# A change to a kernel

A Trainium2 kernel in raw Bass. Each change is traced through the code before it is run; then its result is given, and at the end why.

## The inputs

From the reference program:

~~~python
D_MODEL = 1024
BATCH = 1
SEQ = 512
DEPTH = 1
DEC_BATCH = 8
DEC_SEQ = 16
PAST_LEN = 512
CHUNK = 64
N_MEM = 256
EPS = 1e-6
GDN_HEADS = 4
GDN_DK = 128
GDN_DV = 128
GDN_CONV = 4
GDN_QK = GDN_HEADS * GDN_DK
GDN_V = GDN_HEADS * GDN_DV
GDN_CONV_DIM = 2 * GDN_QK + GDN_V
SC_DIM = 256
SC_GROUPS = 4
SC_CONV = 3
SB_HEADS = 4
SB_DH = 64
SB_W = SB_HEADS * SB_DH
SB_BLOCK = 128
D_MIX = GDN_V + SC_DIM + SB_W
IN_SIZES = (GDN_QK, GDN_QK, GDN_V, GDN_V, GDN_HEADS, GDN_HEADS,
            SC_DIM, SC_DIM, SC_DIM, SB_W, SB_W, SB_W)
D_IN = 2 * GDN_QK + 2 * GDN_V + 2 * GDN_HEADS + 3 * SC_DIM + 3 * SB_W
MEM_HEADS = 4
MEM_DH = 128
MEM_W = MEM_HEADS * MEM_DH
D_FF = 2816
FFN_CONV = 3
kernel_name = "hybrid_streaming_encoder_step"
F32 = jnp.float32
~~~

The reference program's inputs, by name, type and shape:

~~~text
x_prompt: float32 [1, 512, 1024]
x_sample: float32 [8, 16, 1024]
mem_prompt: float32 [1, 256, 1024]
state_gdn: float32 [1, 8, 4, 128, 128]
cache_gdn_conv: float32 [1, 8, 3, 1536]
cache_sc_conv: float32 [1, 8, 2, 256]
cache_sb_k: float32 [1, 8, 512, 4, 64]
cache_sb_v: float32 [1, 8, 512, 4, 64]
cache_mem_k: float32 [1, 8, 256, 4, 128]
cache_mem_v: float32 [1, 8, 256, 4, 128]
cache_ffn_conv: float32 [1, 8, 2, 2816]
norm_mix_g: float32 [1, 1024]
w_in: float32 [1, 1024, 3592]
gdn_conv_w: float32 [1, 4, 1536]
gdn_A_log: float32 [1, 4]
gdn_dt_bias: float32 [1, 4]
gdn_norm_g: float32 [1, 128]
sc_conv_w: float32 [1, 3, 256]
sc_norm_g: float32 [1, 256]
sb_norm_g: float32 [1, 256]
w_mix_out: float32 [1, 1024, 1024]
norm_mem_g: float32 [1, 1024]
mem_in_norm_g: float32 [1, 1024]
w_mq: float32 [1, 1024, 512]
w_mk: float32 [1, 1024, 512]
w_mv: float32 [1, 1024, 512]
mq_norm_g: float32 [1, 128]
mk_norm_g: float32 [1, 128]
w_mo: float32 [1, 512, 1024]
norm_ffn_g: float32 [1, 1024]
w_gate: float32 [1, 1024, 2816]
w_up: float32 [1, 1024, 2816]
ffn_conv_w: float32 [1, 3, 2816]
w_down: float32 [1, 2816, 1024]
~~~

## The kernel

This version passes the check below. Parts that the changes do not touch are left out, as marked.

~~~python
import concourse.bass as bass
from concourse import mybir
from contextlib import ExitStack
F32 = mybir.dt.float32
F32R = mybir.dt.float32r
ALU = mybir.AluOpType
ACT = mybir.ActivationFunctionType
AX = mybir.AxisListType
P = 128
D_MODEL, SEQ, DEC_BATCH, DEC_SEQ, PAST_LEN = 1024, 512, 8, 16, 512
KD = D_MODEL // P
TOK = SEQ + DEC_BATCH * DEC_SEQ
PT = SEQ // P
NT = TOK // P
HALF = TOK // 2
N_MEM, EPS = 256, 1e-6
HEADS, DK = 4, 128
GDN_DIM = 3 * HEADS * DK
SC_DIM, SB_W, SB_DH = 256, 256, 64
D_IN = 3592
D_FF = 2816
FT = D_FF // P
# ... lines 23 to 25 left out
PAD = 3
NEG = -1.0e30
RING = 6
BLK = 2048
LEVELS = 7
SAMPLE_LEVELS = 4
ARENA = 16512
R0 = ARENA
R1 = R0 + NT * D_MODEL * 4
R2 = R1 + 2 * KD * TOK * 4
R3 = R2 + 6 * BLK * 4
R5 = R3 + FT * TOK * 4
def hybrid_step(nc, A, O):
    ctx = ExitStack()
    with ctx:
        at_r5 = [R5]
        def at(name, shape, offset, dt=F32):
            return nc.alloc_sbuf_tensor_at(name, shape, dt, offset=offset)
# ... lines 44 to 54 left out
        xres = at("xres", [P, NT, D_MODEL], R0)
# ... lines 56 to 61 left out
        hhi = at("hhi", [P, KD, TOK], R1, F32R)
        hlo = at("hlo", [P, KD, TOK], R1 + KD * TOK * 4, F32R)
# ... lines 64 to 68 left out
        qkD = at("qkD", [P, NT, HEADS, P], R1 + 10240)
        LT = at("LT", [P, NT, HEADS, P], R1 + 20480)
# ... lines 71 to 83 stand in the diff
        whi = [at(f"whi{n}", [P, BLK], R2 + BLK * 4 * (2 + n), F32R) for n in range(2)]
        wlo = [at(f"wlo{n}", [P, BLK], R2 + BLK * 4 * (4 + n), F32R) for n in range(2)]
# ... lines 86 to 91 left out
        xn = [at(f"xn{n}", [P, D_MODEL], R3 + 8192 + 4096 * n) for n in range(2)]
        junk = at("junk", [P, D_MODEL], R3 + 16384)
# ... lines 94 to 98 left out
        omhi = at("omhi", [P, HEADS, TOK], R3 + 10240, F32R)
        omlo = at("omlo", [P, HEADS, TOK], R3 + 20480, F32R)
        gmem = at("gmem", [P, D_MODEL], R3 + 30720)
        xn2 = [at(f"xn2{n}", [P, D_MODEL], R3 + 34816 + 4096 * n) for n in range(2)]
        junk2 = at("junk2", [P, D_MODEL], R3 + 43008)
# ... lines 104 to 110 stand in the diff
        yc = keep("yc", [P, 2, TOK])
# ... lines 112 to 117 stand in the diff
        up16 = keep("up16", [P, P])
        same16 = keep("same16", [P, P])
# ... lines 120 to 126 left out
        w8hi = keep("w8hi", [P, KD, 8], F32R)
        w8lo = keep("w8lo", [P, KD, 8], F32R)
# ... lines 129 to 137 left out
        stat = keep("stat", [P, 3, 40])
        mstat = keep("mstat", [P, 4, NT, HEADS])
        gba = keep("gba", [P, NT, 8])
# ... lines 141 to 152 left out
        qbl = at("qbl", [P, 2, DEC_BATCH, 32], R0 + 15456)
# ... lines 154 to 161 stand in the diff
        assert R5 + 3296 + D_FF * 4 <= R5 + 15360
        bank = [ctx.enter_context(nc.psum_tensor(f"bank{b}", [P, 512], F32)) for b in range(8)]
        bank_full = [sem(f"bank_full{b}") for b in range(8)]
        bank_free = [sem(f"bank_free{b}") for b in range(8)]
        w_loaded = [sem(f"w_loaded{n}") for n in range(2)]
        s = {n: sem(n) for n in (
            "consts", "small_loaded", "x_loaded0", "x_loaded1", "rstd_ready", "xn_ready", "h_hi_ready",
            "w_hi_ready", "w_lo_ready", "w8_ready", "kstep", "conv_done", "silu_done", "sq_ready", "rinv_ready",
            "l2_done", "gates", "gates_act", "rhs_ready", "dif_ready", "dt_ready", "dtu_ready", "small_exp",
# ... lines 171 to 177 stand in the diff
            return t[:, :, :].rearrange("p a b -> p (a b)")
        def quad(b):
            return bank[b][:, :].rearrange("p (a b) -> p a b", a=4)
# ... lines 181 to 194 left out
        ends = {}
        def filled(eng, key):
            b, n = use[key]
            eng.wait_ge(bank_full[b], n)
            return b
        def evacuated(eng, key):
            b, n = use[key]
            eng.wait_ge(bank_free[b], n)
        def passed(eng, key):
            kind, what = ends[key]
            if kind == "bank":
                filled(eng, what)
            else:
                eng.wait_ge(s["kstep"], what)
        blocks = []
        def cols(w, c0, n=256):
# ... lines 211 to 218 left out
        B_MV = [rows(A["w_mv"], k, 4, 0) for k in (0, 4)]
        B_OUT = [[rows(A["w_mix_out"], k, 4, 512 * h) for k in (0, 4)] for h in range(2)]
        B_MQ = [cols(A["w_mq"], 256 * n) for n in range(2)]
        B_MO = [[rows(A["w_mo"], 0, 4, 512 * h)] for h in range(2)]
# ... lines 223 to 225 left out
        def wv(t, i):
            _, nk, n = blocks[i]
            return t[i % 2][:, 0:nk * n].rearrange("p (k c) -> p k c", k=nk)
# ... lines 229 to 242 left out
        SB_ITEMS = [("p", h, i) for h in range(HEADS) for i in range(PT)] + [("s", p, None) for p in range(4)]
# ... lines 244 to 247 left out
        def _(pe):
            T = nc.tensor
            def take(key, long=False):
                if long:
                    b = RING + ring_at[1] % 2
                    ring_at[1] += 1
                else:
                    b = ring_at[0] % RING
                    ring_at[0] += 1
                turns[b] += 1
                use[key] = (b, turns[b])
                if turns[b] > 1:
                    pe.wait_ge(bank_free[b], turns[b] - 1)
                return b
            def done(ins, key):
                ins.then_inc(bank_full[use[key][0]], 1)
            def step(ins, key):
                ins.then_inc(s["kstep"], 1)
                ksteps[0] += 1
                ends[key] = ("k", ksteps[0])
# ... lines 268 to 284 left out
            def down(name, half, blks, left, tiles, ready=None):
# ... lines 286 to 289 left out
                for i in blks:
                    pe.wait_ge(s["w_lo_ready"], i + 1)
                    wh, wl = wv(whi, i), wv(wlo, i)
                    for kk in range(blocks[i][1]):
# ... lines 294 to 303 left out
                        if k < nk - 1:
                            step(ins, (name, half, k))
                        else:
# ... lines 307 to 312 stand in the diff
                    b = take((kind, n, g))
                    for j in range(4):
                        ins = T.transpose(bank[b][:, j * P:(j + 1) * P], src[:, (4 * g + j) * P:(4 * g + j + 1) * P],
                                          ident[:, :])
                    done(ins, (kind, n, g))
# ... lines 318 to 325 left out
            for n in range(2 + NT):
                turn_rows("norm1", n, xn[n % 2], n + 1)
            for n in range(2, 2 + NT):
# ... lines 329 to 345 stand in the diff
                    b = take(("l2", c, h))
                    done(T.matmul(bank[b][:, 0:HALF], ones[:, :], sqA[c % 2][:, h * HALF:(h + 1) * HALF],
# ... lines 348 to 353 left out
            for hp in range(2):
                for g, ts in enumerate(((0, 1, 2, 3), (4,))):
                    b = take(("kT", hp, g))
                    for j, t in enumerate(ts):
                        ins = T.transpose(bank[b][:, j * P:(j + 1) * P], ckv[:, t, hp * P:(hp + 1) * P], ident[:, :])
# ... lines 359 to 365 stand in the diff
                for j in range(4):
                    ins = T.transpose(bank[b][0:27, j * P:(j + 1) * P], cst[:, 4 * g + j, :], ident[:, :])
                done(ins, ("strow", g))
            b = take(("strow", 3))
# ... lines 370 to 375 stand in the diff
                for h in range(HEADS):
# ... lines 377 to 381 left out
            def scores(n):
                kind, x, i = SB_ITEMS[n]
# ... lines 384 to 595 left out
            for f in range(8):
                pe.wait_ge(s["sqf_ready"], f + 1)
                for h in range(2):
                    b = take(("gn", f, h))
# ... lines 600 to 609 stand in the diff
            for n in range(2):
# ... lines 611 to 618 left out
            def mem_scores(i):
                for g in range(2):
                    b = take(("ms", i, g))
                    for j in range(2):
                        h = 2 * g + j
                        ins = T.matmul(bank[b][:, j * N_MEM:(j + 1) * N_MEM], qm[:, h, i * P:(i + 1) * P], memkT[:, h, :],
                                       start=True, stop=True)
                    done(ins, ("ms", i, g))
            def mem_probs(i):
                pe.wait_ge(s["prob_ready"], i + 1)
                for g in range(2):
                    b = take(("pT", i, g))
                    for j in range(4):
                        h, nb = 2 * g + j // 2, j % 2
                        ins = T.transpose(bank[b][:, j * P:(j + 1) * P], probs[i % 2][:, h, nb * P:(nb + 1) * P],
                                          ident[:, :])
                    done(ins, ("pT", i, g))
            def mem_values(i):
                for g in range(2):
                    evacuated(pe, ("pT", i, g))
                b = take(("om", i))
                for h in range(HEADS):
                    for nb in range(2):
# ... lines 642 to 677 stand in the diff
                b = take(("ms", PT, g))
                for j in range(2):
                    for nb in range(2):
# ... lines 681 to 709 stand in the diff
                ins = T.transpose(bank[b][:, 16 * j:16 * j + 16], frow[:, j * P:(j + 1) * P], ident[0:16, 0:16])
# ... lines 711 to 731 left out
        def _(sp):
# ... lines 733 to 756 left out
            for col, name in ((0, "sb_k"), (256, "sb_v")):
                D(O["p_" + name].rearrange("(t p) c -> p t c", p=P), ckv[:, 0:PT, col:col + 256]).then_inc(s["out_sb"], 16)
                D(O["s_" + name], ckv[:, PT, col:col + 256]).then_inc(s["out_sb"], 16)
# ... lines 760 to 762 left out
            def load_v(bt):
                D(vraw[bt % 4][:, :, :], A["cache_sb_v"][bt].rearrange("(j p) c -> p j c", p=P))\
# ... lines 765 to 783 stand in the diff
                    load_k(4 + 2 * x + b2)
# ... lines 785 to 789 left out
            for bt in range(DEC_BATCH):
                D(stS[:, bt, :, :], A["state_gdn"][bt].rearrange("h k v -> k h v")).then_inc(s["st_loaded"], 16)
            evacuated(sp, ("dS", PT - 1))
            D(O["p_gdn_state"].rearrange("h k v -> k h v"), stP[:, :, :]).then_inc(s["out_pstate"], 16)
# ... lines 794 to 796 left out
            for bt in range(DEC_BATCH):
                D(O["s_gdn_state"][bt].rearrange("h k v -> k h v"), stS[:, bt, :, :]).then_inc(s["out_sstate"], 16)
            sp.wait_ge(s["ylo_ready"], 8)
            D(xres[:, 0:PT, :], A["x_prompt"].rearrange("(t p) c -> p t c", p=P)).then_inc(s["xres_loaded"], 16)
            D(xres[:, PT, :], A["x_sample"]).then_inc(s["xres_loaded"], 16)
            D(gmem[:, :], A["norm_mem_g"].partition_broadcast(P)).then_inc(s["gm_loaded"], 16)
            D(frow[0:16, :], A["cache_ffn_conv"].rearrange("b t c -> (b t) c")).then_inc(s["f_loaded"], 16)
            with nc.allow_non_contiguous_dma(reason="a few weights of one element per partition"):
                for k in range(3):
# ... lines 806 to 826 stand in the diff
                evacuated(sp, ("frow", g))
            D(O["p_ffn_conv"], fsrow[0:2, :]).then_inc(s["out_frows"], 16)
            D(O["s_ffn_conv"], fsrow[2:18, :]).then_inc(s["out_frows"], 16)
            for i in range(B_DN[1][0] + 2, NB):
                load_w(i)
            for t in range(NT):
# ... lines 833 to 835 left out
                D(dst, xres[:, t, :]).then_inc(s["out_y"], 16)
# ... lines 837 to 843 left out
            def link(ins):
                chain[0] += 1
                ins.then_inc(s["pool_chain"], 1)
                pool.wait_ge(s["pool_chain"], chain[0])
# ... lines 848 to 942 left out
        def _(act_e):
# ... lines 944 to 946 left out
            def link(ins):
                chain[0] += 1
                ins.then_inc(s["act_chain"], 1)
                e.wait_ge(s["act_chain"], chain[0])
            def cut_hi(i):
                e.wait_ge(w_loaded[i % 2], 16 * (i // 2 + 1))
                if i >= 2:
                    passed(e, i - 2)
                V(wv(whi, i), wv(wraw, i), ACT.Copy).then_inc(s["w_hi_ready"], 1)
            def rstd(col, n=1, width=D_MODEL):
                link(V(stat[:, 1, col:col + n], stat[:, 0, col:col + n], ACT.Ln, bias=epsc[:, :], scale=1.0 / width))
                V(stat[:, 2, col:col + n], stat[:, 1, col:col + n], ACT.Exp, scale=-0.5).then_inc(s["rstd_ready"], 1)
            def hi_part(kind, n, dst):
                for g in range(2):
                    b = filled(e, (kind, n, g))
                    V(dst[:, 4 * g:4 * g + 4], quad(b), ACT.Copy).then_inc(s["h_hi_ready"], 1)
# ... lines 963 to 997 left out
            for n in range(12):
# ... lines 999 to 1005 left out
                for c in range(2):
                    ct = 2 * n + c
                    keys = [(("in", n), c, h) for h in range(2)]
                    if ct < 12:
                        if ct >= 2:
                            e.wait_ge(s["conv_done"], ct - 1)
# ... lines 1012 to 1014 left out
                    elif n not in (10,):
# ... lines 1016 to 1018 left out
                        fn = ACT.Silu if n < 8 else ACT.Copy
# ... lines 1020 to 1026 stand in the diff
            link(V(gtmp[:, 1], gtmp[:, 1], ACT.Exp, scale=-1.0))
            V(gtmp[:, 1], gtmp[:, 1], ACT.Ln, bias=ones[:, 0:1])
            V(nA[:, :], nA[:, :], ACT.Exp).then_inc(s["gates_act"], 1)
            cut_hi(13)
            for t in range(NT):
# ... lines 1032 to 1034 left out
                V(ckv[:, t, :], bank[b][:, :], ACT.Copy).then_inc(bank_free[b], 1)
# ... lines 1036 to 1043 left out
            for t in range(2):
                b = filled(e, ("mk", 0, t))
                for h in range(HEADS):
                    ins = V(junk_mk[:, h, :], bank[b][:, h * P:(h + 1) * P], ACT.Square,
                            accum_out=stat[:, 0, 17 + 4 * t + h:18 + 4 * t + h])
# ... lines 1049 to 1051 left out
            for t in range(2):
                b = filled(e, ("mv", 0, t))
                V(memv[:, t, :], bank[b][:, :], ACT.Copy).then_inc(bank_free[b], 1)
            cut_hi(18)
            cut_hi(19)
# ... lines 1057 to 1063 stand in the diff
                if kind == "s":
                    for b2 in range(2):
                        bt = 2 * x + b2
                        for hp in range(2):
# ... lines 1068 to 1073 left out
                            V(kTs[b2][:, hp, :], bank[b][:, :], ACT.Copy).then_inc(bank_free[b], 1)
# ... lines 1075 to 1141 left out
            for f in range(8):
# ... lines 1143 to 1153 left out
                if f >= 1:
                    e.wait_ge(s["y_ready"], f)
# ... lines 1156 to 1173 stand in the diff
                        b = filled(e, (("mq", n), c, h))
                        V(qm[:, 2 * n + c, h * HALF:(h + 1) * HALF], bank[b][:, 0:HALF], ACT.Copy)\
# ... lines 1176 to 1188 left out
            def soft(i):
                e.wait_ge(s["max_ready"], i + 1)
                if i >= 2:
                    filled(e, ("pT", i - 2, 1))
                for h in range(HEADS):
                    b = filled(e, ("ms", i, h // 2)) if h % 2 == 0 else b
                    ins = V(probs[i % 2][:, h, :], bank[b][:, (h % 2) * N_MEM:(h % 2 + 1) * N_MEM], ACT.Exp,
                            bias=mstat[:, 1, i, h:h + 1], scale=mscale, accum_out=mstat[:, 2, i, h:h + 1])
                    if h % 2:
                        ins.then_inc(bank_free[b], 1)
            def prob_turned(i):
                if i >= 2:
                    filled(e, ("om", i - 2))
                for g in range(2):
                    b = filled(e, ("pT", i, g))
                    V(probT[i % 2][:, 2 * g:2 * g + 2, :, :].rearrange("p h n t -> p (h n t)"), bank[b][:, :], ACT.Copy)\
                        .then_inc(bank_free[b], 1)
# ... lines 1206 to 1232 stand in the diff
                    if ct >= 2:
                        e.wait_ge(s["ffn_conv"], ct - 1)
                    to_conv(ct, [(("gate", j), c, h) for h in range(2)])
                cut_hi(28 + 2 * j)
                for c in range(2):
                    ct = 2 * j + c
                    e.wait_ge(s["ffn_conv"], ct + 1)
                    V(act[:, ct, :], act[:, ct, :], ACT.Silu).then_inc(s["ffn_silu"], 1)
# ... lines 1241 to 1258 left out
        def _(dve):
            V = nc.vector
            chain = [0]
            def link(ins):
                chain[0] += 1
                ins.then_inc(s["dve_chain"], 1)
                dve.wait_ge(s["dve_chain"], chain[0])
# ... lines 1266 to 1270 left out
            def lo_part(kind, n, hi, lo):
                for g in range(2):
                    lo_part.count += 1
                    dve.wait_ge(s["h_hi_ready"], lo_part.count)
                    b, _ = use[(kind, n, g)]
                    V.tensor_tensor(lo[:, 4 * g:4 * g + 4], quad(b), hi[:, 4 * g:4 * g + 4].bitcast(F32), ALU.subtract)\
                        .then_inc(bank_free[b], 1)
# ... lines 1278 to 1289 left out
            def conv(t, out, w, taps, state, npads):
# ... lines 1291 to 1296 left out
                for k in range(taps):
# ... lines 1298 to 1306 left out
                    if k < taps - 1:
                        link(ins)
# ... lines 1309 to 1315 stand in the diff
                evacuated(dve, keys[0])
                evacuated(dve, keys[1])
                conv(t, qkvz[:, ct, :], gcw[:, ct, :], 4, cst[:, ct, :], 3).then_inc(s["conv_done"], 1)
# ... lines 1319 to 1348 left out
            for c in range(8):
                unit(c)
                if c + 2 < 8:
                    square(c + 2)
# ... lines 1353 to 1361 stand in the diff
            link(V.tensor_scalar(gtmp[:, 0], gtmp[:, 0], 1.0, None, ALU.add))
# ... lines 1363 to 1365 left out
            V.scalar_tensor_tensor(out=gdec[:, :, :], in0=gtmp[:, 2], scalar=-1.0, in1=spread(nA[:, :], 1, [P, NT, HEADS]),
                                   op0=ALU.mult, op1=ALU.mult).then_inc(s["gates"], 1)
            for t in range(2):
                dve.wait_ge(s["rstd_ready"], 2 + NT + t + 1)
# ... lines 1370 to 1375 left out
            for g in range(3):
                b = filled(dve, ("strow", g))
# ... lines 1378 to 1385 stand in the diff
                for h in range(2):
# ... lines 1387 to 1392 left out
            for n in range(NI):
                kind, x, i = SB_ITEMS[n]
# ... lines 1395 to 1484 left out
            for f in range(8):
# ... lines 1486 to 1490 left out
                    ins = V.tensor_tensor(mixed(f), mixed(f), qkvz[:, 12 + f, :], ALU.mult)
# ... lines 1492 to 1519 stand in the diff
                if h >= 2:
# ... lines 1521 to 1524 left out
            for h in range(HEADS):
                dve.wait_ge(s["qr_ready"], h + 1)
                V.scalar_tensor_tensor(out=qm[:, h, :], in0=qm[:, h, :], scalar=gmq[:, :], in1=rM[h % 2][:, :],
                                       op0=ALU.mult, op1=ALU.mult).then_inc(s["qm_ready"], 1)
# ... lines 1529 to 1541 stand in the diff
                for h in range(HEADS):
                    ins = V.tensor_scalar(probs[i % 2][:, h, :], probs[i % 2][:, h, :], mstat[:, 3, i, h:h + 1], None, ALU.mult)
                ins.then_inc(s["prob_ready"], 1)
            def om_part(i):
                dve.wait_ge(s["om_hi"], i + 1)
# ... lines 1547 to 1571 stand in the diff
            evacuated(dve, ("cacheF", 0))
            for j in range(FT // 2):
                for c in range(2):
                    ct = 2 * j + c
# ... lines 1576 to 1579 left out
                    conv(t, act[:, ct, :], fcw[:, ct, :], 3, fcst[:, ct, :], 2).then_inc(s["ffn_conv"], 1)
                for c in range(2):
                    ct = 2 * j + c
                    dve.wait_ge(s["ffn_silu"], ct + 1)
                    for h in range(2):
                        b = filled(dve, (("up", j), c, h))
                        hs = slice(h * HALF, (h + 1) * HALF)
                        V.tensor_tensor(act[:, ct, hs], act[:, ct, hs], bank[b][:, 0:HALF], ALU.mult).then_inc(bank_free[b], 1)
            def act_lo(n):
                half, k = divmod(n, FT)
                dve.wait_ge(s["ahi_ready"], n + 1)
                V.tensor_tensor(hlo[:, n % KD, :], act[:, k, :], hhi[:, n % KD, :].bitcast(F32), ALU.subtract)\
# ... lines 1592 to 1605 stand in the diff
        "w_mv", "mq_norm_g", "mk_norm_g", "w_mo", "norm_ffn_g", "w_gate", "w_up", "ffn_conv_w", "w_down"]
# ... lines 1607 to 1623 left out
    arrays, A, O = {}, {}, {}
# ... lines 1625 to 1628 left out
        A[name] = nc.dram_tensor(f"in_{name}", a.shape, F32, kind="ExternalInput").ap()
    for name, shape, _ in _OUTS:
        O[name] = nc.dram_tensor(f"out_{name}", shape, F32, kind="ExternalOutput").ap()
# ... lines 1632 to 1634 left out
~~~

## The check

Each version is built for the chip and then run in the instruction-level simulator with its race detector on. The run must end, and the outputs must be finite and agree with the reference within bounds. A version can fail by a data race, a semaphore race, a deadlock, NaN or inf, wrong values, a read of memory that it has not written, or a refusal by the build. The simulator fills memory that was never written with NaN and refuses most reads of bytes that still belong to an earlier tile. The race detector takes semaphore waits and drains, with what follows from them, as order. Queue order serves between TensorE's matmuls and transposes, except in the row-tile case below; on another engine it does not order a compute instruction's write after an earlier compute instruction's read, whatever the distance. It also counts as data races, when nothing orders them, two engines on one PSUM bank and 32-partition quadrant, reads included; two matmuls from different row tiles of one tiling mode into one bank and quadrant; and two Pool instructions in which different Q7 cores both read or both write the same 16 partitions, the cores being counted from each operand's start partition. A wait on an engine's compute instruction covers its earlier compute instructions. Most reads of SBUF or PSUM bytes last written under another tensor's name are refused, padding included.

## Change 1, to the kernel above

~~~diff
--- before.py
+++ after.py
@@ -71,13 +71,15 @@
         XY = at("XY", [P, NT, HEADS, P], R1 + 30720)
         stS = at("stS", [P, DEC_BATCH, HEADS, P], R1 + 20480)
         stP = at("stP", [P, HEADS, P], R1 + 20480 + 16384)
-        mkraw = [at(f"mkraw{n}", [P, 2, 512], R1 + 4096 * n) for n in range(2)]
+        mkraw = [at(f"mkraw{n}", [P, 2, 512], R1 + 4096 * n) for n in range(DEC_BATCH)]
+        kmT = [at(f"kmT{n}", [P, HEADS, N_MEM], R1 + 4096 * (DEC_BATCH + n)) for n in range(2)]
         mkout = at("mkout", [P, 2, 512], R1 + 36864)
         vmask = [at(f"vmask{n}", [P, DEC_BATCH, P], R0 + 4096 * n) for n in range(2)]
         sqG = [at(f"sqG{n}", [P, TOK], R0 + 2560 * n) for n in range(2)]
         rG = [at(f"rG{n}", [P, TOK], R0 + 5120 + 2560 * n) for n in range(2)]
         sqA = [at(f"sqA{n}", [P, TOK], R5 + 2560 * n) for n in range(2)]
         rA = [at(f"rA{n}", [P, TOK], R5 + 5120 + 2560 * n) for n in range(2)]
+        gT = at("gT", [8, TOK], R5 + 5120)
         sqM = [at(f"sqM{n}", [P, TOK], R3 + 30720 + 2560 * n) for n in range(2)]
         rM = [at(f"rM{n}", [P, TOK], R3 + 35840 + 2560 * n) for n in range(2)]
         wraw = [at(f"wraw{n}", [P, BLK], R2 + BLK * 4 * n) for n in range(2)]
@@ -104,7 +106,6 @@
         gffn = at("gffn", [P, D_MODEL], R3 + 47104)
         probs = [at(f"probs{n}", [P, HEADS, N_MEM], R3 + 30720 + 4096 * n) for n in range(2)]
         probT = [at(f"probT{n}", [P, HEADS, 2, P], R3 + 38912 + 4096 * n) for n in range(2)]
-        kmT = at("kmT", [P, HEADS, N_MEM], R3 + 47104)
         stsb = at("stsb", [P, 2, HEADS, P], R3 + 51200)
         act = at("act", [P, FT, TOK], R3)
         ckv = keep("ckv", [P, NT, 512])
@@ -112,6 +113,8 @@
         memkT = keep("memkT", [P, HEADS, N_MEM])
         memv = keep("memv", [P, 2, 512])
         cb = [keep(f"cb{n}", [P, 672]) for n in range(2)]
+        xn3 = [at(f"xn3{n}", [P, D_MODEL], at_r5[0] - 2 * 2688 - 4096 * (2 - n)) for n in range(2)]
+        junk3 = at("junk3", [P, D_MODEL], at_r5[0] - 2 * 2688)
         ident = keep("ident", [P, P])
         ones = keep("ones", [P, P])
         uptri = keep("uptri", [P, P])
@@ -154,8 +157,8 @@
         fcw = at("fcw", [P, FT, 3], R5)
         cacheF = at("cacheF", [P, FT, 16], R5 + 288)
         fcst = at("fcst", [P, FT, 18], R5 + 1696)
-        strow = at("strow", [27, GDN_DIM], R0 + 0)
-        scsrow = at("scsrow", [18, SC_DIM], R0 + 6144)
+        strow = at("strow", [27, GDN_DIM], R1 + 24576)
+        scsrow = at("scsrow", [18, SC_DIM], R1 + 24576 + 6144)
         frow = at("frow", [16, D_FF], R5 + 3296)
         fsrow = at("fsrow", [18, D_FF], R5 + 3296)
         assert at_r5[0] <= 229344, at_r5[0]
@@ -171,7 +174,7 @@
             "lt_ready", "xt0_ready", "lm_ready", "kd_ready", "vc_loaded0", "vc_loaded1", "vc_loaded2", "vc_loaded3", "kc_loaded0", "kc_loaded1", "kc_loaded2",
             "kc_loaded3", "A_ready", "q_blocks", "st_loaded", "vm_ready", "sqf_ready", "rf_ready", "y_ready",
             "yhi_ready", "ylo_ready", "xres_loaded", "gm_loaded", "f_loaded", "qsq_ready", "qr_ready", "qm_ready",
-            "max_ready", "prob_ready", "mc_loaded0", "mc_loaded1", "om_hi", "ffn_conv", "ffn_silu", "ahi_ready",
+            "max_ready", "prob_ready", *[f"mc_loaded{n}" for n in range(DEC_BATCH)], "om_hi", "ffn_conv", "ffn_silu", "ahi_ready",
             "alo_ready", "out_sb", "out_mk", "out_mv", "out_rows", "out_frows", "out_pstate", "out_sstate",
             "out_y", "dve_chain", "act_chain", "pool_chain")}
         def flat(t):
@@ -307,6 +310,24 @@
                             ends[(name, half, k)] = ("bank", keys[-1])
                         k += 1
                     ends[i] = ends[(name, half, k - 1)]
+            def rows_tile(name, half, blks, left, t):
+                b = take((name, half, t))
+                k, tt = 0, slice(t * P, (t + 1) * P)
+                nk = sum(blocks[i][1] for i in blks)
+                for i in blks:
+                    if t == 0:
+                        pe.wait_ge(s["w_lo_ready"], i + 1)
+                    wh, wl = wv(whi, i), wv(wlo, i)
+                    for kk in range(blocks[i][1]):
+                        hi, lo = left(half, k)
+                        T.matmul(bank[b][:, :], hi[:, tt], wh[:, kk, :], start=(k == 0), stop=False)
+                        T.matmul(bank[b][:, :], hi[:, tt], wl[:, kk, :], start=False, stop=False)
+                        ins = T.matmul(bank[b][:, :], lo[:, tt], wh[:, kk, :], start=False, stop=(k == nk - 1))
+                        k += 1
+                done(ins, (name, half, t))
+                if t == NT - 1:
+                    for i in blks:
+                        ends[i] = ("bank", (name, half, t))
             def turn_rows(kind, n, src, ready):
                 pe.wait_ge(s["xn_ready"], ready)
                 for g in range(2):
@@ -329,17 +350,23 @@
                 for g in range(2):
                     evacuated(pe, ("norm1", n, g))
             pe.wait_ge(s["w8_ready"], 2)
-            b = take(("gates", 0), long=True)
-            for t in range(NT):
-                o = bank[b][:, 8 * t:8 * t + 8]
-                tt = slice(t * P, (t + 1) * P)
+            for h in range(2):
+                b = take(("gates", h))
+                hs = slice(h * HALF, (h + 1) * HALF)
                 for k in range(KD):
-                    T.matmul(o, hhi[:, k, tt], w8hi[:, k, :], start=(k == 0), stop=False)
-                    T.matmul(o, hhi[:, k, tt], w8lo[:, k, :], start=False, stop=False)
-                    ins = T.matmul(o, hlo[:, k, tt], w8hi[:, k, :], start=False, stop=(k == KD - 1))
-            done(ins, ("gates", 0))
+                    T.matmul(bank[b][0:8, 0:HALF], w8hi[:, k, :], hhi[:, k, hs], start=(k == 0), stop=False)
+                    T.matmul(bank[b][0:8, 0:HALF], w8hi[:, k, :], hlo[:, k, hs], start=False, stop=False)
+                    ins = T.matmul(bank[b][0:8, 0:HALF], w8lo[:, k, :], hhi[:, k, hs], start=False, stop=(k == KD - 1))
+                done(ins, ("gates", h))
             for n in range(8):
                 across(("in", n), B_IN[n], hhi, hlo)
+                if n == 0:
+                    evacuated(pe, ("gates", 0))
+                    evacuated(pe, ("gates", 1))
+                    b = take(("gates", 2))
+                    for t in range(NT):
+                        ins = T.transpose(bank[b][:, 8 * t:8 * t + 8], gT[0:8, t * P:(t + 1) * P], ident[0:8, 0:8])
+                    done(ins, ("gates", 2))
             for c in range(8):
                 pe.wait_ge(s["sq_ready"], c + 1)
                 for h in range(2):
@@ -359,7 +386,6 @@
                     done(ins, ("kT", hp, g))
             mleft = lambda h, k: (mhi[:, k, :], mlo[:, k, :])
             down("mk", 0, B_MK, mleft, 2)
-            down("mv", 0, B_MV, mleft, 2)
             pe.wait_ge(s["conv_done"], 14)
             for g in range(3):
                 b = take(("strow", g))
@@ -370,6 +396,7 @@
             for j in range(2):
                 ins = T.transpose(bank[b][0:18, j * P:(j + 1) * P], scst[:, j, :], ident[:, :])
             done(ins, ("strow", 3))
+            down("mv", 0, B_MV, mleft, 2)
             for t in range(2):
                 evacuated(pe, ("mk", 0, t))
                 b = take(("memkT", t))
@@ -600,10 +627,13 @@
                     done(T.matmul(bank[b][:, 0:HALF], (ones if f < 4 else same64)[:, :],
                                   sqG[f % 2][:, h * HALF:(h + 1) * HALF], start=True, stop=True), ("gn", f, h))
             ready_y = lambda h, k: pe.wait_ge(s["ylo_ready"], k + 1)
-            for half in range(2):
-                down("out", half, B_OUT[half], lambda h, k: (hhi[:, k, :], hlo[:, k, :]), NT, ready_y)
-            for n in range(NT):
-                turn_rows("norm2", n, xn2[n % 2], 2 + NT + n + 1)
+            left_y = lambda h, k: (hhi[:, k, :], hlo[:, k, :])
+            down("out", 0, B_OUT[0], left_y, NT, ready_y)
+            for n in range(NT + 1):
+                if n < NT:
+                    rows_tile("out", 1, B_OUT[1], left_y, n)
+                if n >= 1:
+                    turn_rows("norm2", n - 1, xn2[(n - 1) % 2], 2 + NT + n)
             for n in range(NT):
                 for g in range(2):
                     evacuated(pe, ("norm2", n, g))
@@ -642,36 +672,39 @@
                         ins = T.matmul(bank[b][:, h * P:(h + 1) * P], memv[:, nb, h * P:(h + 1) * P],
                                        probT[i % 2][:, h, nb, :], start=(nb == 0), stop=(nb == 1))
                 done(ins, ("om", i))
-            mem_scores(0)
-            for i in range(PT + 1):
-                if i + 1 < PT:
-                    mem_scores(i + 1)
-                if i < PT:
-                    mem_probs(i)
-                if i >= 1:
-                    mem_values(i - 1)
             sT = [take(("sT", nb), long=True) for nb in range(2)]
-            for bt in range(DEC_BATCH):
-                pe.wait_ge(s[f"mc_loaded{bt % 2}"], 16 * (bt // 2 + 1))
+            def sample_keys(bt):
+                pe.wait_ge(s[f"mc_loaded{bt}"], 16)
                 for nb in range(2):
                     b = take(("km", bt, nb))
                     for h in range(HEADS):
-                        ins = T.transpose(bank[b][:, h * P:(h + 1) * P], mkraw[bt % 2][:, nb, h * P:(h + 1) * P],
+                        ins = T.transpose(bank[b][:, h * P:(h + 1) * P], mkraw[bt][:, nb, h * P:(h + 1) * P],
                                           ident[:, :])
                     done(ins, ("km", bt, nb))
+            def sample_scores(bt):
                 for nb in range(2):
                     evacuated(pe, ("km", bt, nb))
                 for nb in range(2):
                     for h in range(HEADS):
                         c0 = h * P + DEC_SEQ * bt
-                        ins = T.matmul(bank[sT[nb]][:, c0:c0 + DEC_SEQ], kmT[:, h, nb * P:(nb + 1) * P],
+                        ins = T.matmul(bank[sT[nb]][:, c0:c0 + DEC_SEQ], kmT[bt % 2][:, h, nb * P:(nb + 1) * P],
                                        qm[:, h, SEQ + DEC_SEQ * bt:SEQ + DEC_SEQ * (bt + 1)], start=True, stop=True)
                     if bt == DEC_BATCH - 1:
                         done(ins, ("sT", nb))
                 if bt < DEC_BATCH - 1:
                     step(ins, ("sT", bt))
-                else:
-                    ends[("sT", bt)] = ("bank", ("sT", 1))
+            mem_scores(0)
+            for i in range(PT):
+                if i + 1 < PT:
+                    mem_scores(i + 1)
+                sample_keys(2 * i)
+                mem_probs(i)
+                sample_scores(2 * i)
+                sample_keys(2 * i + 1)
+                if i >= 1:
+                    mem_values(i - 1)
+                sample_scores(2 * i + 1)
+            mem_values(PT - 1)
             for nb in range(2):
                 evacuated(pe, ("sT", nb))
             for g in range(2):
@@ -681,29 +714,35 @@
                         ins = T.transpose(bank[b][:, (2 * j + nb) * P:(2 * j + nb + 1) * P], stsb[:, nb, 2 * g + j, :],
                                           ident[:, :])
                 done(ins, ("ms", PT, g))
+            def mem_out(n):
+                evacuated(pe, ("om", n))
+                for half in range(2):
+                    rows_tile("mo", half, B_MO[half], lambda h, k: (omhi[:, k, :], omlo[:, k, :]), n)
+            def turn_norm3(n):
+                turn_rows("norm3", n, xn3[n % 2], 2 + 2 * NT + n + 1)
+            mem_out(0)
+            mem_out(1)
             mem_probs(PT)
+            mem_out(2)
             for g in range(2):
                 evacuated(pe, ("pT", PT, g))
             b = take(("om", PT))
             for bt in range(DEC_BATCH):
-                pe.wait_ge(s[f"mc_loaded{bt % 2}"], 16 * (4 + bt // 2 + 1))
+                pe.wait_ge(s[f"mc_loaded{bt}"], 32)
                 for h in range(HEADS):
                     for nb in range(2):
                         c0 = h * P + DEC_SEQ * bt
-                        ins = T.matmul(bank[b][:, c0:c0 + DEC_SEQ], mkraw[bt % 2][:, nb, h * P:(h + 1) * P],
+                        ins = T.matmul(bank[b][:, c0:c0 + DEC_SEQ], mkraw[bt][:, nb, h * P:(h + 1) * P],
                                        probT[PT % 2][:, h, nb, DEC_SEQ * bt:DEC_SEQ * (bt + 1)],
                                        start=(nb == 0), stop=(nb == 1))
-                if bt < DEC_BATCH - 1:
-                    step(ins, ("omv", bt))
-                else:
-                    done(ins, ("om", PT))
-                    ends[("omv", bt)] = ("bank", ("om", PT))
-            for i in range(NT):
-                evacuated(pe, ("om", i))
-            for half in range(2):
-                down("mo", half, B_MO[half], lambda h, k: (omhi[:, k, :], omlo[:, k, :]), NT)
-            for n in range(NT):
-                turn_rows("norm3", n, xn2[n % 2], 2 + 2 * NT + n + 1)
+            done(ins, ("om", PT))
+            turn_norm3(0)
+            turn_norm3(1)
+            mem_out(3)
+            turn_norm3(2)
+            mem_out(4)
+            turn_norm3(3)
+            turn_norm3(4)
             pe.wait_ge(s["f_loaded"], 32)
             b = take(("cacheF", 0))
             for j in range(FT):
@@ -765,19 +804,23 @@
                     .then_inc(s[f"vc_loaded{bt % 4}"], 16)
             for bt in range(4):
                 load_k(bt)
-                load_v(bt)
+            load_v(0)
+            load_v(1)
+            for g in range(4):
+                evacuated(sp, ("strow", g))
+            D(O["p_gdn_conv"], strow[0:3, :]).then_inc(s["out_rows"], 16)
+            D(O["s_gdn_conv"], strow[3:27, :]).then_inc(s["out_rows"], 16)
+            D(O["p_sc_conv"], scsrow[0:2, :]).then_inc(s["out_rows"], 16)
+            D(O["s_sc_conv"], scsrow[2:18, :]).then_inc(s["out_rows"], 16)
             for t in range(2):
                 evacuated(sp, ("mk", 0, t))
             D(O["p_mem_k"].rearrange("(t p) c -> p t c", p=P), mkout[:, :, :]).then_inc(s["out_mk"], 16)
             for t in range(2):
                 evacuated(sp, ("mv", 0, t))
             D(O["p_mem_v"].rearrange("(t p) c -> p t c", p=P), memv[:, :, :]).then_inc(s["out_mv"], 16)
-            for g in range(4):
-                evacuated(sp, ("strow", g))
-            D(O["p_gdn_conv"], strow[0:3, :]).then_inc(s["out_rows"], 16)
-            D(O["s_gdn_conv"], strow[3:27, :]).then_inc(s["out_rows"], 16)
-            D(O["p_sc_conv"], scsrow[0:2, :]).then_inc(s["out_rows"], 16)
-            D(O["s_sc_conv"], scsrow[2:18, :]).then_inc(s["out_rows"], 16)
+            sp.wait_ge(s["out_rows"], 64)
+            load_v(2)
+            load_v(3)
             for x in (0, 1):
                 for b2 in range(2):
                     filled(sp, ("kc", 2 * x + b2, 1))
@@ -806,21 +849,15 @@
                     D(fcw[:, :, k], A["ffn_conv_w"][k, :].rearrange("(j p) -> p j", p=P)).then_inc(s["f_loaded"], 16)
             for i in range(B_OUT[1][1] + 1, B_GU[0][0]):
                 load_w(i)
+            D(gffn[:, :], A["norm_ffn_g"].partition_broadcast(P)).then_inc(s["gm_loaded"], 16)
             def load_mem(bt, name):
-                D(mkraw[bt % 2][:, :, :], A[name][bt].rearrange("(j p) c -> p j c", p=P))\
-                    .then_inc(s[f"mc_loaded{bt % 2}"], 16)
+                D(mkraw[bt][:, :, :], A[name][bt].rearrange("(j p) c -> p j c", p=P)).then_inc(s[f"mc_loaded{bt}"], 16)
             filled(sp, (("mq", 1), 1, 1))
             for bt in range(DEC_BATCH):
-                if bt >= 2:
-                    filled(sp, ("km", bt - 2, 1))
                 load_mem(bt, "cache_mem_k")
             for bt in range(DEC_BATCH):
-                if bt < 2:
-                    filled(sp, ("km", 6 + bt, 1))
-                else:
-                    passed(sp, ("omv", bt - 2))
+                filled(sp, ("km", bt, 1))
                 load_mem(bt, "cache_mem_v")
-            D(gffn[:, :], A["norm_ffn_g"].partition_broadcast(P)).then_inc(s["gm_loaded"], 16)
             for i in range(B_GU[0][0], B_DN[1][0] + 2):
                 load_w(i)
             for g in range(6):
@@ -1020,7 +1057,7 @@
                         for h in range(2):
                             b = filled(e, keys[h])
                             V(dst[:, h * HALF:(h + 1) * HALF], bank[b][:, 0:HALF], fn).then_inc(bank_free[b], 1)
-            evacuated(e, ("gates", 0))
+            evacuated(e, ("gates", 2))
             e.wait_ge(s["gates_act"], 1)
             V(gtmp[:, 0], gba[:, :, 0:4], ACT.Exp, scale=-1.0)
             link(V(gtmp[:, 1], gtmp[:, 3], ACT.Abs))
@@ -1057,7 +1094,7 @@
             for t in range(2):
                 b = filled(e, ("memkT", t))
                 V(memkT[:, :, t * P:(t + 1) * P], quad(b), ACT.Copy).then_inc(bank_free[b], 1)
-            e.wait_ge(s["out_rows"], 64)
+            filled(e, ("mv", 0, 1))
             scale = SB_DH ** -0.5
             def sb_in(n):
                 kind, x, i = SB_ITEMS[n]
@@ -1156,18 +1193,22 @@
                     V(hhi[:, f - 1, :], mixed(f - 1), ACT.Copy).then_inc(s["yhi_ready"], 1)
             e.wait_ge(s["y_ready"], 8)
             V(hhi[:, 7, :], mixed(7), ACT.Copy).then_inc(s["yhi_ready"], 1)
-            for i in range(20, 24):
-                cut_hi(i)
-            def norm_rows(kind, base, name):
-                for n in range(NT):
-                    for half in range(2):
-                        evacuated(e, (name, half, n))
-                    link(V(junk2[:, :], xres[:, n, :], ACT.Square, accum_out=stat[:, 0, base + n:base + n + 1]))
-                    rstd(base + n)
-                    if n >= 1:
-                        hi_part(kind, n - 1, hhi[:, :, (n - 1) * P:n * P])
-                hi_part(kind, PT, hhi[:, :, PT * P:TOK])
-            norm_rows("norm2", 7, "out")
+            def square_rows(n, base, name, junk):
+                for half in range(2):
+                    evacuated(e, (name, half, n))
+                link(V(junk[:, :], xres[:, n, :], ACT.Square, accum_out=stat[:, 0, base + n:base + n + 1]))
+                rstd(base + n)
+            def norm_hi(kind, n):
+                hi_part(kind, n, hhi[:, :, n * P:(n + 1) * P])
+            cut_hi(20)
+            cut_hi(21)
+            for n in range(NT):
+                square_rows(n, 7, "out", junk2)
+                if n >= 1:
+                    norm_hi("norm2", n - 1)
+            norm_hi("norm2", PT)
+            cut_hi(22)
+            cut_hi(23)
             for n in range(2):
                 for c in range(2):
                     for h in range(2):
@@ -1206,27 +1247,38 @@
             def om_part(i):
                 b = filled(e, ("om", i))
                 V(omhi[:, :, i * P:(i + 1) * P], quad(b), ACT.Copy).then_inc(s["om_hi"], 1)
+            def sample_keys(bt):
+                if bt >= 2:
+                    passed(e, ("sT", bt - 2))
+                b = filled(e, ("km", bt, 0))
+                V(kmT[bt % 2][:, :, 0:P], quad(b), ACT.Copy).then_inc(bank_free[b], 1)
             soft(0)
-            for i in range(PT + 1):
+            for i in range(PT):
                 if i + 1 < PT:
                     soft(i + 1)
-                if i < PT:
-                    prob_turned(i)
+                sample_keys(2 * i)
+                prob_turned(i)
+                sample_keys(2 * i + 1)
                 if i >= 1:
                     om_part(i - 1)
-            for bt in range(DEC_BATCH):
-                if bt >= 1:
-                    passed(e, ("sT", bt - 1))
-                b = filled(e, ("km", bt, 0))
-                V(kmT[:, :, 0:P], quad(b), ACT.Copy).then_inc(bank_free[b], 1)
+            om_part(PT - 1)
             b = filled(e, ("sT", 0))
             V(stsb[:, 0, :, :], quad(b), ACT.Copy).then_inc(bank_free[b], 1)
             soft(PT)
+            square_rows(0, 12, "mo", junk3)
             prob_turned(PT)
+            square_rows(1, 12, "mo", junk3)
             om_part(PT)
+            norm_hi("norm3", 0)
+            norm_hi("norm3", 1)
+            square_rows(2, 12, "mo", junk3)
+            square_rows(3, 12, "mo", junk3)
+            norm_hi("norm3", 2)
+            square_rows(4, 12, "mo", junk3)
             cut_hi(26)
+            norm_hi("norm3", 3)
+            norm_hi("norm3", 4)
             cut_hi(27)
-            norm_rows("norm3", 12, "mo")
             for j in range(FT // 2):
                 for c in range(2):
                     ct = 2 * j + c
@@ -1309,7 +1361,13 @@
                 return ins
             def pads(t, cache, n):
                 link(V.tensor_copy(conv_s(t)[:, :, PAD - n:PAD], cache.rearrange("p (b t) -> p b t", b=DEC_BATCH)))
+            for h in range(2):
+                b = filled(dve, ("gates", h))
+                V.tensor_copy(gT[:, h * HALF:(h + 1) * HALF], bank[b][0:8, 0:HALF]).then_inc(bank_free[b], 1)
             for ct in range(12):
+                if ct == 2:
+                    b = filled(dve, ("gates", 2))
+                    V.tensor_copy(flat(gba), bank[b][:, 0:8 * NT]).then_inc(bank_free[b], 1)
                 keys = [(("in", ct // 2), ct % 2, h) for h in range(2)]
                 t = cb[ct % 2]
                 pads(t, cacheT[:, ct, :], 3)
@@ -1353,9 +1411,7 @@
                 if c == 5:
                     short_conv(0)
                     short_conv(1)
-            b = filled(dve, ("gates", 0))
-            V.tensor_copy(flat(gba), bank[b][:, 0:8 * NT]).then_inc(bank_free[b], 1)
-            evacuated(dve, ("gates", 0))
+            evacuated(dve, ("gates", 2))
             V.tensor_tensor(gtmp[:, 3], gba[:, :, 4:8], spread(dtb[:, :], 1, [P, NT, HEADS]), ALU.add)\
                 .then_inc(s["gates_act"], 1)
             dve.wait_ge(s["gates_act"], 2)
@@ -1378,8 +1434,8 @@
                 V.tensor_copy(strow[:, g * 512:(g + 1) * 512], bank[b][0:27, :]).then_inc(bank_free[b], 1)
             b = filled(dve, ("strow", 3))
             V.tensor_copy(scsrow[:, :], bank[b][0:18, 0:SC_DIM]).then_inc(bank_free[b], 1)
+            filled(dve, ("mv", 0, 1))
             link(V.memset(qbl[:, :, :, :], 0.0))
-            dve.wait_ge(s["out_rows"], 64)
             for t in att_m:
                 V.memset(t[:, 640:641], 1.0)
             for c in range(2):
@@ -1492,28 +1548,30 @@
                 ins.then_inc(s["y_ready"], 1)
                 if f + 2 < 8:
                     group_square(f + 2)
-            def add_res(name, half):
-                for t in range(NT):
-                    b = filled(dve, (name, half, t))
-                    c = slice(512 * half, 512 * half + 512)
-                    V.tensor_tensor(xres[:, t, c], xres[:, t, c], bank[b][:, :], ALU.add).then_inc(bank_free[b], 1)
-            def norm_rows(kind, base, g):
-                for n in range(NT):
-                    dve.wait_ge(s["rstd_ready"], {"norm2": 10, "norm3": 15}[kind] + n)
-                    if n >= 2:
-                        filled(dve, (kind, n - 2, 1))
-                    V.scalar_tensor_tensor(out=xn2[n % 2][:, :], in0=xres[:, n, :], scalar=stat[:, 2, base + n:base + n + 1],
-                                           in1=g[:, :], op0=ALU.mult, op1=ALU.mult).then_inc(s["xn_ready"], 1)
-                    if n >= 1:
-                        c = slice((n - 1) * P, n * P)
-                        lo_part(kind, n - 1, hhi[:, :, c], hlo[:, :, c])
-                c = slice(PT * P, TOK)
-                lo_part(kind, PT, hhi[:, :, c], hlo[:, :, c])
+            def add_res(name, half, t):
+                b = filled(dve, (name, half, t))
+                c = slice(512 * half, 512 * half + 512)
+                V.tensor_tensor(xres[:, t, c], xres[:, t, c], bank[b][:, :], ALU.add).then_inc(bank_free[b], 1)
+            def scaled_rows(kind, n, base, g, xn):
+                evacuated(dve, ({"norm2": "out", "norm3": "mo"}[kind], 1, n))
+                dve.wait_ge(s["rstd_ready"], {"norm2": 10, "norm3": 15}[kind] + n)
+                if n >= 2:
+                    filled(dve, (kind, n - 2, 1))
+                V.scalar_tensor_tensor(out=xn[n % 2][:, :], in0=xres[:, n, :], scalar=stat[:, 2, base + n:base + n + 1],
+                                       in1=g[:, :], op0=ALU.mult, op1=ALU.mult).then_inc(s["xn_ready"], 1)
+            def norm_lo(kind, n):
+                c = slice(n * P, (n + 1) * P)
+                lo_part(kind, n, hhi[:, :, c], hlo[:, :, c])
             dve.wait_ge(s["xres_loaded"], 32)
-            add_res("out", 0)
-            add_res("out", 1)
+            for n in range(NT):
+                add_res("out", 0, n)
             dve.wait_ge(s["gm_loaded"], 16)
-            norm_rows("norm2", 7, gmem)
+            for n in range(NT):
+                add_res("out", 1, n)
+                scaled_rows("norm2", n, 7, gmem, xn2)
+                if n >= 1:
+                    norm_lo("norm2", n - 1)
+            norm_lo("norm2", PT)
             def q_square(h):
                 for g in range(2):
                     evacuated(dve, (("mq", h // 2), h % 2, g))
@@ -1529,13 +1587,14 @@
                 if h + 2 < HEADS:
                     q_square(h + 2)
             mscale = DK ** -0.5
-            def soft(i):
+            def soft_max(i):
                 for g in range(2):
                     b = filled(dve, ("ms", i, g))
                     ins = V.tensor_reduce(mstat[:, 0, i, 2 * g:2 * g + 2],
                                           bank[b][:, :].rearrange("p (h n) -> p h n", h=2), AX.X, ALU.max)
                 link(ins)
                 V.tensor_scalar(mstat[:, 1, i, :], mstat[:, 0, i, :], -mscale, None, ALU.mult).then_inc(s["max_ready"], 1)
+            def soft_norm(i):
                 for g in range(2):
                     evacuated(dve, ("ms", i, g))
                 link(V.reciprocal(mstat[:, 3, i, :], mstat[:, 2, i, :]))
@@ -1547,25 +1606,47 @@
                 b, _ = use[("om", i)]
                 c = slice(i * P, (i + 1) * P)
                 V.tensor_tensor(omlo[:, :, c], quad(b), omhi[:, :, c].bitcast(F32), ALU.subtract).then_inc(bank_free[b], 1)
-            soft(0)
-            for i in range(PT + 1):
+            def sample_keys(bt):
+                if bt >= 2:
+                    passed(dve, ("sT", bt - 2))
+                b = filled(dve, ("km", bt, 1))
+                V.tensor_copy(kmT[bt % 2][:, :, P:N_MEM], quad(b)).then_inc(bank_free[b], 1)
+            soft_max(0)
+            soft_norm(0)
+            for i in range(PT):
                 if i + 1 < PT:
-                    soft(i + 1)
+                    soft_max(i + 1)
+                sample_keys(2 * i)
+                if i + 1 < PT:
+                    soft_norm(i + 1)
+                sample_keys(2 * i + 1)
                 if i >= 1:
                     om_part(i - 1)
-            for bt in range(DEC_BATCH):
-                if bt >= 1:
-                    passed(dve, ("sT", bt - 1))
-                b = filled(dve, ("km", bt, 1))
-                V.tensor_copy(kmT[:, :, P:N_MEM], quad(b)).then_inc(bank_free[b], 1)
+            om_part(PT - 1)
             b = filled(dve, ("sT", 1))
             V.tensor_copy(stsb[:, 1, :, :], quad(b)).then_inc(bank_free[b], 1)
-            soft(PT)
+            soft_max(PT)
+            soft_norm(PT)
+            def add_mem(n):
+                add_res("mo", 0, n)
+                add_res("mo", 1, n)
+            dve.wait_ge(s["gm_loaded"], 32)
+            add_mem(0)
+            scaled_rows("norm3", 0, 12, gffn, xn3)
+            add_mem(1)
+            scaled_rows("norm3", 1, 12, gffn, xn3)
+            add_mem(2)
             om_part(PT)
-            add_res("mo", 0)
-            add_res("mo", 1)
-            dve.wait_ge(s["gm_loaded"], 32)
-            norm_rows("norm3", 12, gffn)
+            norm_lo("norm3", 0)
+            norm_lo("norm3", 1)
+            scaled_rows("norm3", 2, 12, gffn, xn3)
+            add_mem(3)
+            scaled_rows("norm3", 3, 12, gffn, xn3)
+            norm_lo("norm3", 2)
+            add_mem(4)
+            scaled_rows("norm3", 4, 12, gffn, xn3)
+            norm_lo("norm3", 3)
+            norm_lo("norm3", 4)
             dve.wait_ge(s["f_loaded"], 64)
             b = filled(dve, ("cacheF", 0))
             V.tensor_copy(flat(cacheF), bank[b][:, 0:16 * FT]).then_inc(bank_free[b], 1)
@@ -1592,14 +1673,16 @@
                     .then_inc(s["alo_ready"], 1)
             for n in range(FT + 4):
                 act_lo(n)
-            add_res("dn", 0)
+            for n in range(NT):
+                add_res("dn", 0, n)
             for g in range(6):
                 b = filled(dve, ("frow", g))
                 w = min(4, FT - 4 * g) * P
                 V.tensor_copy(fsrow[:, 512 * g:512 * g + w], bank[b][0:18, 0:w]).then_inc(bank_free[b], 1)
             for n in range(FT + 4, 2 * FT):
                 act_lo(n)
-            add_res("dn", 1)
+            for n in range(NT):
+                add_res("dn", 1, n)
 _INS = ["x_prompt", "x_sample", "mem_prompt", "state_gdn", "cache_gdn_conv", "cache_sc_conv", "cache_sb_k", "cache_sb_v",
         "cache_mem_k", "cache_mem_v", "cache_ffn_conv", "norm_mix_g", "w_in", "gdn_conv_w", "gdn_A_log", "gdn_dt_bias",
         "gdn_norm_g", "sc_conv_w", "sc_norm_g", "sb_norm_g", "w_mix_out", "norm_mem_g", "mem_in_norm_g", "w_mq", "w_mk",
~~~

### Trace

1. Hunks in order.
- Allocations: `mkraw` grows to eight tiles, `kmT` becomes two tiles in R1, `gT` goes at R5+5120, `xn3`/`junk3` are placed back from the end of the region kept so far, and `strow`/`scsrow` move from R0 to R1.
- Semaphores: `mc_loaded0..7`.
- PE: `rows_tile`; gates computed transposed and turned back; `mv` after `strow`; `out` half 1 interleaved with norm2; sample keys interleaved with prompt memory attention; `mo` interleaved with norm3.
- SP: row stores moved, `load_v(2)`/`load_v(3)` later, `gffn` earlier, new cache loads.
- ACT and DVE: matching reorders, with `out_rows` waits replaced by `filled(("mv", 0, 1))`.

2. Addresses. R0=16512, R1=36992, R2=77952, R3=127104, R5=183424. `mkraw0..7` fill R1 to R1+32768, and `kmT0..1` fill R1+32768 to R1+40960, which is R2 exactly. This is the `hhi`/`hlo` region.

3. Do cache loads overwrite `hhi` while `mq` reads it? SP issues them after `filled(sp, (("mq", 1), 1, 1))`, the last `mq` group, so PE has finished reading. Does the V load overwrite K rows too soon? `filled(sp, ("km", bt, 1))` covers all eight transposes of that tile. PE waits 16 for K and 32 for V; the V increments follow the K wait through `km`. Each tile has its own semaphore, so no mixing arises.

4. Does norm3's write to `hhi` hit live `mkraw`? ACT runs `norm_hi("norm3", 0)` after `om_part(PT)`, which waits for `("om", 4)`, the last reader of `mkraw7`. DVE writes `hlo` after `h_hi_ready`. Closed.

5. Gates. `bank[b][0:8, 0:320]` is within one bank. `gT` is written by DVE in two halves of 320 columns, and PE waits for both evacuations before five transposes. `rA0` shares those bytes, but its later writes follow l2 results, which PE produces after these transposes. Ring: gates take two banks and `in 0` four, then `("gates", 2)` takes the first gates bank, freed before ct 0. No cycle; at ct=2 DVE evacuates it.

6. `out` half 1 with norm2. Could `norm_hi("norm2", 0)` overwrite columns that `rows_tile` still needs? It writes columns 0..127; tile 0 of half 1 has been read before PE's norm2 transposes, and later tiles read 128 up. Ready value: row n-1 waits `2 + NT + n`, so row 0 waits 8, the former value. Ring trip: half 0 takes b0..b4, tile 0 b5, tile 1 b0, norm2 row 0 b1 and b2, tile 2 b3, row 1 b4 and b5, tile 3 b0. From tile 1 on, each former user is freed by DVE earlier in its order. Last: row 4 reuses tile 3 and part of row 2, both freed. `cut_hi(22)` now follows the loop, and block 20 ends at `("out", 1, 4)`, issued by then.

7. `gm_loaded` now has a second load issued earlier. Could it meet the wait for 16? The `gffn` load follows the loads of blocks 22 to 25. The body of `load_w` is left out; reuse of `wraw` by block 25 requires block 23's cut, and `cut_hi(23)` follows norm2, hence DVE's wait. No mixing is shown.

8. Memory attention order. PE: ms0, ms1, km0, pT0, scores 0, km1, scores 1. ACT: soft 0, soft 1, key 0, pT0, key 1. DVE: max 0, norm 0, max 1, key 0, norm 1, key 1. `pT0` reuses ms0's banks, freed by ACT. A middle trip, i=2: `sample_keys(4)` waits for `("sT", 2)`, a step already issued. Last: bt=7 ends with `sT` full. No cycle.

9. Tail: ms4 takes two banks, mo0 and mo1 four, `pT4` reuses ms4, mo2 reuses mo0 after `add_mem(0)`. ACT's `square_rows(1)` follows `prob_turned(PT)`, which PE reaches before mo2. `square_rows(3)` needs `add_mem(3)`, behind `scaled_rows(2)`, whose rstd is ready. Orders of `h_hi_ready` are 0..4 on both engines. This progresses.

10. `strow` in R1+24576..30720 overlaps LT and stS. Stores are followed by `sp.wait_ge(s["out_rows"], 64)` before `load_v(2)`, which can carry order into later work; the deciding consumers are left out.

11. `xn3` and `junk3`. `memkT` and `memv` are 4096 bytes each and `cb` is 2 × 2688, kept consecutively. At `junk3`'s offset `cb0` starts; `xn3[1]`, 4096 below it, is exactly `memv`, and `xn3[0]` is `memkT`. Who still reads them? PE's `mem_values(3)` reads `memv`; DVE's `om_part(3)` precedes, so that closes.

12. There is another reader: `D(O["p_mem_v"]..., memv[:, :, :]).then_inc(s["out_mv"], 16)`. DVE's `scaled_rows("norm3", 1, 12, gffn, xn3)` writes those bytes. What orders it after that DMA's read? DVE's printed waits there are `gm_loaded` 32, bank fills and frees, and `rstd_ready`. None is `out_mv`. SP's later DMAs do not help: the Trainium skill's DMA page says completion is not FIFO per issuing engine and only the completion semaphore tells that a DMA is done. `out_mv` is incremented, and no printed line waits on it before the tail. The earlier kernel never rewrote `memv`, so it needed no such wait. The access is left unordered.

13. `junk3` covers all of `cb0` and 1408 bytes of `cb1`, and `cb` is used again by the FFN convolution. `pads` rewrites only the sample columns, through `conv_s`. Whether the prompt's leading columns are rewritten per use stands in left-out lines. If they are set once, the FFN would read `junk3`'s bytes; this stays conditional.

14. Weighing: the reordering and bank cycles hold. The first fault in time is the `xn3[1]` write over `memv` with the `p_mem_v` store unfenced, shown by the printed lines, ahead of the conditional `cb` padding. The forecast is a data race between the `out_mv` DMA read and the DVE write, unless a left-out line waits for `out_mv`.

Verdict before the run: it fails with a data race (chance of passing: 34 in 100).

### Result

The version read memory that it had not written, or went out of bounds.

~~~text
RuntimeError: Attempt to read data for sbuf tensor cb0_151 (id: 108) accessed memory that's potentially conflicting with
  - junk3_155 (line 43, 
~~~

## Trying a fix

Step 13 found it: the refused read is of `cb0`, whose bytes `junk3` overwrote, likely at padding set once. Placing `junk3` on retired `probT1` spares both `cb` tiles and keeps the schedule. Step 12's `out_mv` order is missing too, so DVE waits for it.

~~~diff
--- before.py
+++ after.py
@@ -115,5 +115,5 @@
         cb = [keep(f"cb{n}", [P, 672]) for n in range(2)]
         xn3 = [at(f"xn3{n}", [P, D_MODEL], at_r5[0] - 2 * 2688 - 4096 * (2 - n)) for n in range(2)]
-        junk3 = at("junk3", [P, D_MODEL], at_r5[0] - 2 * 2688)
+        junk3 = at("junk3", [P, D_MODEL], R3 + 43008)
         ident = keep("ident", [P, P])
         ones = keep("ones", [P, P])
@@ -1632,4 +1632,5 @@
                 add_res("mo", 1, n)
             dve.wait_ge(s["gm_loaded"], 32)
+            dve.wait_ge(s["out_mv"], 16)
             add_mem(0)
             scaled_rows("norm3", 0, 12, gffn, xn3)
~~~

`junk3` now ends at R3+47104, where `gffn` begins. ACT writes it after `om_part(PT - 1)`, hence after PE's last use of `probT1`; `probT0` serves the sample row. One store supplies the 16 for `out_mv`, issued far earlier, so no cycle arises. No space is added. The main risk is a race over the moved `strow` against left-out writers. Chance of passing: 76 in 100.

The patched version passed the check.

The refusal at `cb0` is gone, and the moved `junk3` cures it; the patched version was not run on a chip. `square_rows` with `junk2` would do the same, since both start at R3+43008. "`out_mv` order is missing too" is not shown: the failing run's message does not name `memv`, and a wait that DVE already has, `dve.wait_ge(s["xres_loaded"], 32)`, speaks against it, as the hindsight below explains. No run tested that wait alone, and it likely adds order that the check does not need. The rest of the change stays.

## Why change 1 failed

The deciding rule comes from the check: most reads of SBUF or PSUM bytes last written under another tensor's name are refused, padding included. Before the change both norms squared rows into `junk2`, in R3, so nothing disturbed the `cb` tiles between the two convolutions. A chip would be harmed too (not run) if the prompt's padding is set once, as the count below suggests: squares would enter the first prompt tokens' convolution instead of zeros. The lines that set and read that padding are left out, so this part is inferred.

The trace in hindsight. Step 13 found the right bytes but left them "conditional", and step 14 ranked them below the `memv` store. The printed GDN loop could have settled more: `t = cb[ct % 2]`, `pads(t, cacheT[:, ct, :], 3)`, two `evacuated` waits and `conv(...)` stand together, with no write of the prompt columns. A tile has 672 columns; three for the prompt's padding, 512 prompt tokens and eight groups of 3 + 16 make 667, so zeros set once are the natural reading. The step did not do that count.

Step 12 took the absence of a printed `out_mv` wait as an unordered access. Its sentence that SP's later DMAs do not help is false for a store that only reads `memv`: within one ring a later packet's write comes after an earlier packet's read. The later `xres` loads span 128 partitions, as the store does, so both should use the same 16 engines, and DVE waits for `xres_loaded` 32 before it writes `xn3[1]`. This takes `D` to issue on SP's queue, since its definition is left out. The patched version adds that wait together with the move of `junk3`, so its pass does not show that the order was missing. Step 14's "shown by the printed lines" claimed more than step 12 had.

To carry over. When a new scratch tile is laid over a buffer that is used again later, list every column the later reader takes and who rewrites it after the scratch, constant padding set once included.
